# A change to a kernel

A Trainium2 kernel in Tile for eight cores. Each change is traced through the code before it is run; then its result is given, and at the end why.

## The inputs

From the reference program:

~~~python
D_MODEL = 1024
BATCH = 1
SEQ = 256
DEPTH = 1
MEM_LEN = 256
MOBA_HEADS = 8
MOBA_HEAD_DIM = 64
MOBA_BLOCK = 256
MOBA_TOPK = 3
MOBA_Q_CHUNK = 32
RET_HEADS = 4
RET_QK_DIM = 128
RET_V_DIM = 128
RET_CHUNK = 128
ROPE_BASE = 10000.0
MEM_HEADS = 4
MEM_HEAD_DIM = 128
REL_BUCKETS = 32
REL_MAX_DIST = 2048
D_FF = 2816
CONV_WIDTH = 3
EPS = 1e-6
NEG_INF = -1e30
MOBA_W = MOBA_HEADS * MOBA_HEAD_DIM
RET_QK_W = RET_HEADS * RET_QK_DIM
RET_V_W = RET_HEADS * RET_V_DIM
MEM_W = MEM_HEADS * MEM_HEAD_DIM
IN_SIZES = (MOBA_W, MOBA_W, MOBA_W, RET_QK_W, RET_QK_W, RET_V_W, RET_V_W, MEM_W, D_MODEL, D_MODEL, D_MODEL)
IN_SPLIT_AT = tuple(int(s) for s in np.cumsum(IN_SIZES)[:-1])
D_IN = int(sum(IN_SIZES))
kernel_name = "hybrid_moba_retention_memory_block"
_drawn_inputs = setup_float32
def setup_float32(seed: int = 0) -> dict:
    key = jax.random.key(0)
    ks = jax.random.split(key, 18)
    f32 = jnp.float32
    L = DEPTH
    def dense(k, shape, fan_in):
        return jax.random.normal(k, shape, f32) * fan_in ** -0.5
    def gain(k, shape):
        return 1.0 + 0.02 * jax.random.normal(k, shape, f32)
    return {
        "x": jax.random.normal(ks[0], (BATCH, SEQ, D_MODEL), f32),
        "mem": jax.random.normal(ks[1], (BATCH, MEM_LEN, D_MODEL), f32),
        "g_mix": gain(ks[2], (L, D_MODEL)),
        "w_in": dense(ks[3], (L, D_MODEL, D_IN), D_MODEL),
        "rel_bias": 0.5 * jax.random.normal(ks[4], (REL_BUCKETS, MOBA_HEADS), f32),
        "ret_gn_gain": gain(ks[5], (L, RET_V_W)),
        "g_mem": gain(ks[6], (L, D_MODEL)),
        "w_mem_kv": dense(ks[7], (L, D_MODEL, 2 * MEM_W), D_MODEL),
        "w_br_attn": dense(ks[8], (L, MOBA_W, D_MODEL), MOBA_W),
        "w_br_ret": dense(ks[9], (L, RET_V_W, D_MODEL), RET_V_W),
        "w_br_mem": dense(ks[10], (L, MEM_W, D_MODEL), MEM_W),
        "w_out": dense(ks[11], (L, D_MODEL, D_MODEL), D_MODEL),
        "g_ffn": gain(ks[12], (L, D_MODEL)),
        "w_up": dense(ks[13], (L, D_MODEL, 2 * D_FF), D_MODEL),
        "conv_w": dense(ks[14], (L, CONV_WIDTH, 2 * D_FF), CONV_WIDTH),
        "conv_b": 0.02 * jax.random.normal(ks[15], (L, 2 * D_FF), f32),
        "w_down": dense(ks[16], (L, D_FF, D_MODEL), D_FF),
        "g_final": gain(ks[17], (D_MODEL,)),
    }
def setup_float32(seed=0):
    import zlib
    import numpy as np
    out = dict(_drawn_inputs(seed))
    spreads = {}
    factors = {'g_mix': 3.677,
     'ret_gn_gain': 7.899,
     'g_mem': 8.0,
     'g_ffn': 13.132,
     'conv_b': 12.597,
     'g_final': 8.229,
     'rel_bias': 2.822}
    for name, (base, spread) in spreads.items():
        noise = np.random.default_rng([zlib.crc32(name.encode()), seed]).standard_normal(out[name].shape)
        drawn = base * np.exp(spread * noise) if base else spread * noise
        out[name] = jnp.asarray(drawn.astype(out[name].dtype))
    for name, factor in factors.items():
        out[name] = (out[name] * factor).astype(out[name].dtype)
    return out
def setup_inputs():
    return {k: jnp.asarray(v).astype(jnp.bfloat16) for k, v in setup_float32(0).items()}
~~~

## The kernel

This version passes the check below.

~~~python
import math
import numpy as np
import ml_dtypes
import concourse.bass as bass
from concourse import mybir
BF = mybir.dt.bfloat16
F32 = mybir.dt.float32
U16 = mybir.dt.uint16
AF = mybir.ActivationFunctionType
OP = mybir.AluOpType
AX = mybir.AxisListType
EPS = 1e-6
GROUP = [list(range(8))]
def input_shard_spec():
    r8 = ("core_a", "core_b", "hbm")
    return {
        "rel_bias": (None, r8),
        "w_br_attn": (None, None, r8),
        "w_br_ret": (None, None, r8),
        "w_br_mem": (None, None, r8),
        "w_out": (None, None, r8),
        "g_ffn": (None, r8),
        "w_down": (None, None, r8),
        "g_final": (r8,),
    }
def _bf(a):
    return np.ascontiguousarray(np.asarray(a, np.float32).astype(ml_dtypes.bfloat16))
def _constants():
    half = 64
    inv = 10000.0 ** (-np.arange(half, dtype=np.float32) / half)
    ang = np.arange(256, dtype=np.float32)[:, None] * inv[None, :]
    cos, sin = np.cos(ang).T, np.sin(ang).T
    cos = np.concatenate([cos, cos], 0)
    sin = np.concatenate([sin, -sin], 0)
    rot = np.concatenate([cos, sin], 1)
    lg = np.log1p(-np.power(2.0, -5.0 - np.arange(4, dtype=np.float32)))
    j = np.arange(128)[:, None]
    i = np.arange(256)[None, :]
    dec = np.zeros((4, 128, 256), np.float32)
    for h in range(4):
        dec[h] = np.where(i >= j, np.exp(lg[h] * np.maximum(i - j, 0)), 0.0) * (128 ** -0.5)
    onehot = np.zeros((33, 512), np.float32)
    for jj in range(511):
        d = jj - 255
        if d < 0:
            onehot[32, jj] = -1e30
            continue
        if d < 16:
            b = d
        else:
            b = 16 + int(np.float32(np.log(np.float32(d) / np.float32(16))) / np.float32(math.log(128.0)) * np.float32(16))
            b = min(b, 31)
        onehot[b, jj] = 1.0
    onehot[32, 511] = -1e30
    return _bf(rot), _bf(dec), _bf(onehot)
def kernel(tc, ins, outs):
    nc = tc.nc
    out = outs[0]
    rot_np, dec_np, onehot_np = _constants()
    rot_d = nc.inline_tensor(rot_np, "c_rot")
    dec_d = nc.inline_tensor(dec_np, "c_dec")
    onehot_d = nc.inline_tensor(onehot_np, "c_onehot")
    SYNC = mybir.DependencyInfo(mybir.DependencyClass.Sync, mybir.DependencyReason.DATA)
    def after(one, first):
        tc.add_manual_dep(one.ins, first.ins.name, SYNC)
    w_in = ins["w_in"][0]
    w_kv = ins["w_mem_kv"][0]
    from contextlib import ExitStack
    with ExitStack() as st:
        st.enter_context(tc.manual_schedule())
        cp = st.enter_context(tc.sbuf_pool(name="cp", bufs=1))
        wk = st.enter_context(tc.sbuf_pool(name="wk", bufs=2))
        pst = st.enter_context(tc.psum_pool(name="pst", bufs=2))
        psm = st.enter_context(tc.psum_pool(name="psm", bufs=6))
        def T(shape, dt, name, pool=cp):
            return pool.tile(shape, dt, name=name)
        def PT(name):
            return pst.tile([128, 1024], BF, name=name, tag="tp")
        def PM(name):
            return psm.tile([128, 512], F32, name=name, tag="mm")
        HALF = [slice(0, 128), slice(128, 256)]
        x_sb = [T([128, 1024], BF, f"x{m}") for m in range(2)]
        idj = T([128, 256], BF, "idj")
        ident = idj[:, 0:128]
        flip = idj[:, 128:256]
        oneh = T([33, 512], BF, "oneh")
        relx = T([33, 1], BF, "relx")
        gm = T([128, 2, 8], BF, "gm")
        nc.sync.dma_start(out=x_sb[0][:], in_=ins["x"][0, 0:128, :])
        nc.scalar.dma_start(out=x_sb[1][:], in_=ins["x"][0, 128:256, :])
        warm = T([128, 512], BF, "warm")
        nc.vector.memset(warm[:], 0.0)
        nc.vector.memset(relx[:], 1.0)
        nc.vector.memset(idj[:], 0.0)
        hot = T([128, 1], F32, "hot")
        nc.scalar.activation(hot[:], warm[:, 0:1], AF.Exp)
        nc.gpsimd.dma_start(out=relx[0:32, :], in_=ins["rel_bias"][:, :])
        nc.gpsimd.dma_start(out=oneh[:], in_=onehot_d[:])
        nc.gpsimd.dma_start(out=gm[:, 0, :], in_=ins["g_mix"][0].rearrange("(p k) -> p k", k=8))
        for half, step, base in ((ident, -1, 0), (flip, 1, -127)):
            nc.gpsimd.affine_select(
                out=half, in_=half, compare_op=OP.not_equal, fill=1.0, base=base, pattern=[[step, 128]], channel_multiplier=1
            )
        nc.gpsimd.dma_start(out=gm[:, 1, :], in_=ins["g_mem"][0].rearrange("(p k) -> p k", k=8))
        def keep_warm(n):
            wps = PM("wps")
            while n > 0:
                w = min(n, 4) * 128
                nc.tensor.matmul(wps[:, 0:w], lhsT=warm[:, 0:128], rhs=warm[:, 0:w], start=True, stop=True)
                n -= 4
        pid = nc.partition_id()
        keep_warm(14)
        is_ret = pid < 4
        role = pid // 4
        head = pid % 4
        def wload(dst, src, cond=None):
            kw = {} if cond is None else dict(cond=cond)
            return nc.sync.dma_start(out=dst, in_=src, **kw)
        def pk(w):
            return w.rearrange("(p k) c -> p k c", k=8)
        wa = T([128, 8, 3, 64], BF, "wa")
        for s in range(2):
            wload(wa[:, :, s, :], pk(w_in[:, bass.ds(pid * 64 + 512 * s, 64)]))
        m_sb = [T([128, 1024], BF, f"m{m}") for m in range(2)]
        for m in range(2):
            wload(m_sb[m][:], ins["mem"][0, HALF[m], :], role)
        wq = T([128, 8, 128], BF, "wq")
        wload(wq[:], pk(w_in[:, bass.ds(pid * 128 + role * 1536 + 1536, 128)]))
        rot = T([128, 512], BF, "rot")
        wload(rot[:], rot_d[:], is_ret)
        wkr = T([128, 8, 128], BF, "wkr")
        wvr = T([128, 8, 128], BF, "wvr")
        wgr = T([128, 8, 128], BF, "wgr")
        wkm = T([128, 8, 128], BF, "wkm")
        wvm = T([128, 8, 128], BF, "wvm")
        dec = T([128, 256], BF, "dec")
        wload(wkr[:], pk(w_in[:, bass.ds(head * 128 + 2048, 128)]), is_ret)
        km_load = wload(wkm[:], pk(w_kv[:, bass.ds(head * 128, 128)]), role)
        wload(wvr[:], pk(w_in[:, bass.ds(head * 128 + 2560, 128)]), is_ret)
        wload(wvm[:], pk(w_kv[:, bass.ds(head * 128 + 512, 128)]), role)
        wload(dec[:], dec_d[bass.ds(head, 1), :, :].rearrange("o p f -> (o p) f"), is_ret)
        wload(wgr[:], pk(w_in[:, bass.ds(head * 128 + 3072, 128)]), is_ret)
        wload(wa[:, :, 2, :], pk(w_in[:, bass.ds(pid * 64 + 1024, 64)]))
        wz = T([128, 8, 3, 128], BF, "wz")
        for b in range(3):
            wload(wz[:, :, b, :], pk(w_in[:, bass.ds(pid * 128 + 4096 + 1024 * b, 128)]))
        wba = T([128, 4, 128], BF, "wba")
        wload(wba[:], ins["w_br_attn"][0].rearrange("(p h) c -> p h c", h=4))
        wbr = T([128, 8, 128], BF, "wbr")
        wload(wbr[0:64, :, :], ins["w_br_ret"][0].rearrange("(p h) c -> p h c", h=8))
        wload(wbr[64:128, :, :], ins["w_br_mem"][0].rearrange("(p h) c -> p h c", h=8))
        wu = T([128, 8, 2, 352], BF, "wu")
        def uload(s, k0, n):
            return wload(
                wu[:, k0 : k0 + n, s, :],
                ins["w_up"][0][k0 * 128 : (k0 + n) * 128, bass.ds(pid * 352 + 2816 * s, 352)].rearrange("(k p) c -> p k c", p=128),
            )
        ya_all = T([128, 4, 256], BF, "ya_all")
        yr_all = [T([128, 8, 128], BF, f"yr_all{m}") for m in range(2)]
        mg_all = [T([128, 8, 128], BF, f"mg_all{m}") for m in range(2)]
        h_all = T([128, 2, 8, 128], BF, "h_all")
        ss_all = [T([8, 128], F32, f"ss_all{m}") for m in range(2)]
        a_all = [[T([128, n, 128], BF, f"a_all{m}{i}") for i, n in enumerate((8, 8, 6))] for m in range(2)]
        f_all = [T([128, 8, 132], U16, f"f_all{m}") for m in range(2)]
        cc = st.enter_context(
            tc.collective(
                replica_groups=GROUP,
                shared_outs=[t[:] for t in (ya_all, *yr_all, *mg_all, h_all, *ss_all, *a_all[0], *a_all[1], *f_all)],
                sems=17,
            )
        )
        sems = list(cc.sems)
        def send(dst, src, pat, **sizes):
            s = sems.pop(0)
            inc = cc.remote_dma_broadcast_einops(dst, src, remote_sem=s, repeat=pat, sizes=sizes or None)
            return (s, inc, dst), cc.last_trigger
        def recv(h):
            cc.wait_inc(h[0], h[1], acquire=[h[2]])
        onesb = T([128, 1], BF, "onesb")
        nc.vector.memset(onesb[:], 1.0)
        mhalf = T([128, 2], F32, "mhalf")
        nc.vector.memset(mhalf[:], -0.5)
        epsc = T([128, 1], F32, "epsc")
        nc.vector.memset(epsc[:], EPS)
        onesq = T([128, 128], F32, "onesq")
        nc.vector.memset(onesq[:], 1.0)
        ub = [[T([128, 258], BF, f"ub{s}{i}") for i in range(3)] for s in range(2)]
        for s in range(2):
            for i in range(3):
                nc.vector.memset(ub[s][i][:, 0:2], 0.0)
        gm32 = T([128, 2, 8], F32, "gm32")
        nc.vector.tensor_copy(gm32[:, 0, :], gm[:, 0, :])
        ident32 = T([128, 128], F32, "ident32")
        nc.gpsimd.tensor_copy(ident32[:], ident)
        def rsqrt_cols(dst, src):
            nc.gpsimd.tensor_scalar(dst, src, EPS, None, OP.add)
            nc.gpsimd.tensor_tensor(dst, dst, mhalf[:, 0 : src.shape[1]], OP.pow)
        def row_diag(col, nm):
            dg = T([128, 128], F32, nm)
            nc.vector.tensor_scalar(dg[:], ident32[:], col, None, OP.mult)
            return dg
        def square(src, m, ss):
            junk = wk.tile([128, 1024], BF, name="junk")
            nc.scalar.activation(junk[:], src[m][:], AF.Square, scale=1.0 / 32.0, accum_out=ss[:, m : m + 1])
        def transpose_tiles():
            return [PT("tp"), PT("tp")] + [psm.tile([128, 1024], BF, name="tq", tag="mm") for _ in range(2)]
        def transposed(tps, src, m):
            for q in range(4):
                for k2 in range(2):
                    nc.tensor.transpose(
                        tps[q][:, k2 * 256 + m * 128 : k2 * 256 + m * 128 + 128],
                        src[m][:].rearrange("t (p k) -> t k p", k=8)[:, q * 2 + k2, :],
                        ident,
                    )
        def gained(dstT, tps, gi, k, on_act=False):
            src = tps[k // 2][:, (k % 2) * 256 : (k % 2) * 256 + 256]
            if on_act:
                nc.scalar.activation(dstT[:, k, :], src, AF.Copy, scale=gm32[:, gi, k : k + 1])
            else:
                nc.vector.tensor_scalar(dstT[:, k, :], src, gm32[:, gi, k : k + 1], None, OP.mult)
        def row_scale(rps, dg, rbc):
            for m in range(2):
                nc.tensor.matmul(rps[:, HALF[m]], lhsT=onesq[:], rhs=dg[m][:], start=True, stop=True)
            nc.scalar.activation(rbc[:], rps[:, 0:256], AF.Copy)
        def proj_T(ps, w, xt):
            for k in range(8):
                nc.tensor.matmul(ps, lhsT=w(k), rhs=xt[:, k, :], start=(k == 0), stop=(k == 7))
        def proj_N(ps, w, xt, m):
            for k in range(8):
                nc.tensor.matmul(ps, lhsT=xt[:, k, HALF[m]], rhs=w(k), start=(k == 0), stop=(k == 7))
        xss = T([128, 2], F32, "xss")
        xrs = T([128, 2], F32, "xrs")
        xT = T([128, 8, 256], BF, "xT")
        square(x_sb, 0, xss)
        square(x_sb, 1, xss)
        xtp = transpose_tiles()
        transposed(xtp, x_sb, 0)
        bps = PM("bps")
        nc.tensor.matmul(bps[0:1, 0:384], lhsT=relx[:], rhs=oneh[:, 128:512], start=True, stop=True)
        brow = T([1, 384], BF, "brow")
        brow_done = nc.scalar.activation(brow[:], bps[0:1, 0:384], AF.Copy)
        transposed(xtp, x_sb, 1)
        rsqrt_cols(xrs[:], xss[:])
        toep = T([128, 256], BF, "toep")
        b0 = brow[:]
        nc.gpsimd.dma_start(out=toep[:], in_=bass.AP(tensor=b0.tensor, offset=b0.offset, ap=[list(b0.ap[0]), [1, 128], [1, 256]]))
        after(km_load, brow_done)
        for k in (4, 0, 1, 2, 3):
            gained(xT, xtp, 0, k)
        for k in (6, 7, 5):
            gained(xT, xtp, 0, k, True)
        keep_warm(8)
        xdg = [row_diag(xrs[:, m : m + 1], f"xdg{m}") for m in range(2)]
        xbc = T([128, 256], F32, "xbc")
        qT = T([64, 256], BF, "qT")
        kT = T([64, 256], BF, "kT")
        def moba_qk_proj(split=True):
            qk = PM("qk")
            for j, k in enumerate((4, 6, 0, 7, 1, 2, 5, 3)):
                nc.tensor.matmul(qk[:, 0:256], lhsT=wa[:, k, 0:2, :], rhs=xT[:, k, :], start=(j == 0), stop=(j == 7))
                if split and j == 5:
                    row_scale(PM("xrp"), xdg, xbc)
            return qk
        def moba_qk_evac(qk):
            nc.vector.scalar_tensor_tensor(qT[:], qk[0:64, 0:256], 0.125, xbc[0:64, :], OP.mult, OP.mult)
            nc.vector.tensor_tensor(kT[:], qk[64:128, 0:256], xbc[64:128, :], OP.mult)
        va = T([128, 2, 64], BF, "va")
        pn = T([128, 384], BF, "pn")
        pT = T([128, 384], BF, "pT")
        yaT = T([64, 256], BF, "yaT")
        yT = [T([128, 128], BF, f"yT{m}") for m in range(2)]
        qT2 = T([128, 512], BF, "qT2")
        vr = T([128, 2, 128], BF, "vr")
        tz = T([128, 3, 256], BF, "tz")
        gn = T([128, 1], BF, "gn")
        gf = T([128, 1], BF, "gf")
        cw = T([8, 352], BF, "cw")
        def small_loads():
            nc.gpsimd.dma_start(out=gf[:], in_=ins["g_ffn"][0].rearrange("(p o) -> p o", o=1))
            cwv = ins["conv_w"][0].rearrange("r (s c) -> s r c", s=2)
            for s in range(2):
                nc.gpsimd.dma_start(out=cw[s * 3 : s * 3 + 3, :], in_=cwv[s, :, bass.ds(pid * 352, 352)])
            nc.gpsimd.dma_start(out=cw[6:8, :], in_=ins["conv_b"].rearrange("o (s c) -> (o s) c", s=2)[:, bass.ds(pid * 352, 352)])
        def moba_v():
            vps = PM("vps")
            for m in range(2):
                proj_N(vps[:, m * 64 : m * 64 + 64], lambda k: wa[:, k, 2, :], xT, m)
            return vps
        def moba_vcopy(vps):
            for m in range(2):
                nc.scalar.activation(va[:, m, :], vps[:, m * 64 : m * 64 + 64], AF.Copy, scale=xrs[:, m : m + 1])
        def moba_s(m):
            s = PM("s")
            n = 128 * (m + 1)
            nc.tensor.matmul(s[:, 0:n], lhsT=qT[:, HALF[m]], rhs=kT[:, 0:n], start=True, stop=False)
            nc.tensor.matmul(s[:, 0:128], lhsT=toep[:, HALF[m]], rhs=flip, start=False, stop=(m == 0))
            if m == 1:
                nc.tensor.matmul(s[:, 128:256], lhsT=toep[:, 0:128], rhs=flip, start=False, stop=True)
            return s
        def softmax_a(ps, n, scale, nm):
            mx = T([128, 1], F32, nm + "mx")
            nc.vector.reduce_max(mx[:], ps, axis=AX.X, negate=True)
            if scale is not None:
                nc.vector.tensor_scalar(mx[:], mx[:], scale, None, OP.mult)
            sm = T([128, 1], F32, nm + "sm")
            p = T([128, n], BF, nm + "p")
            nc.scalar.activation(p[:], ps, AF.Exp, bias=mx[:], scale=1.0 if scale is None else scale, accum_out=sm[:])
            return p, sm
        def softmax_b(p, sm, dst):
            nc.vector.reciprocal(sm[:], sm[:])
            nc.vector.tensor_scalar(dst, p[:], sm[:], None, OP.mult)
        def moba_pT():
            tpa = PT("tpa")
            for b in range(3):
                nc.tensor.transpose(tpa[:, b * 128 : b * 128 + 128], pn[:, b * 128 : b * 128 + 128], ident)
            nc.scalar.activation(pT[:], tpa[:, 0:384], AF.Copy)
        def moba_y():
            yps = PM("yps")
            nc.tensor.matmul(yps[0:64, 0:256], lhsT=va[:, 0, :], rhs=pT[:, 0:256], start=True, stop=False)
            nc.tensor.matmul(yps[0:64, 128:256], lhsT=va[:, 1, :], rhs=pT[:, 256:384], start=False, stop=True)
            nc.scalar.activation(yaT[:], yps[0:64, 0:256], AF.Copy)
        def z_part(zp, b, lo, hi):
            for k in range(lo, hi):
                nc.tensor.matmul(zp[:, 0:256], lhsT=wz[:, k, b, :], rhs=xT[:, k, :], start=(k == 0), stop=(k == 7))
        def z_gate(b, zp):
            zs = wk.tile([128, 256], F32, name="zs")
            nc.vector.tensor_tensor(zs[:], zp[:, 0:256], xbc[:], OP.mult)
            nc.scalar.activation(tz[:, b, :], zs[:], AF.Tanh, scale=0.5)
        guard = tc.If(is_ret)
        with guard as arm:
            xh = T([128, 2], F32, "xh")
            nc.gpsimd.tensor_scalar(xh[:], xrs[:], 0.5, None, OP.mult)
            x2 = T([128, 2], F32, "x2")
            nc.gpsimd.tensor_tensor(x2[:], xrs[:], xrs[:], OP.mult)
            xe = T([128, 2], F32, "xe")
            nc.gpsimd.tensor_scalar(xe[:], xss[:], EPS, EPS, OP.add, OP.mult)
            nc.gpsimd.dma_start(out=gn[:], in_=ins["ret_gn_gain"][0][bass.ds(head * 128, 128)].rearrange("(p o) -> p o", o=1))
            moba_qk_evac(moba_qk_proj())
            t1 = T([128, 512], F32, "t1")
            t2 = T([128, 512], F32, "t2")
            def rotary_a(ps, e):
                c = slice(e * 256, e * 256 + 256)
                p = ps[:, 0:256]
                nc.vector.tensor_tensor(t1[:, c], p, rot[:, 0:256], OP.mult)
                nc.vector.tensor_tensor(t2[0:64, c], p[64:128, :], rot[64:128, 256:512], OP.mult)
                nc.vector.tensor_tensor(t2[64:128, c], p[0:64, :], rot[0:64, 256:512], OP.mult)
            def rotary_b(e, eng):
                c = slice(e * 256, e * 256 + 256)
                eng.tensor_tensor(qT2[:, c], t1[:, c], t2[:, c], OP.add)
            rq = PM("rq")
            proj_T(rq[:, 0:256], lambda k: wq[:, k, :], xT)
            rotary_a(rq, 0)
            rotary_b(0, nc.gpsimd)
            small_loads()
            rk = PM("rk")
            proj_T(rk[:, 0:256], lambda k: wkr[:, k, :], xT)
            s0 = moba_s(0)
            s1 = moba_s(1)
            rotary_a(rk, 1)
            e0 = softmax_a(s0[:, 0:128], 128, None, "sa0")
            rotary_b(1, nc.vector)
            vps2 = PM("rv")
            for m in range(2):
                proj_N(vps2[:, HALF[m]], lambda k: wvr[:, k, :], xT, m)
            for m in range(2):
                nc.scalar.activation(vr[:, m, :], vps2[:, HALF[m]], AF.Copy, scale=x2[:, m : m + 1])
            e1 = softmax_a(s1[:, 0:256], 256, None, "sa1")
            gps = [PM(f"rg{m}") for m in range(2)]
            sp = PM("rs")
            nc.tensor.matmul(sp[:, 0:256], lhsT=qT2[:, 256:384], rhs=qT2[:, 0:256], start=True, stop=True)
            nc.tensor.matmul(sp[:, 256:384], lhsT=qT2[:, 384:512], rhs=qT2[:, 128:256], start=True, stop=True)
            sd = T([128, 384], BF, "sd")
            nc.vector.tensor_tensor(sd[:, 0:256], sp[:, 0:256], dec[:], OP.mult)
            nc.vector.tensor_tensor(sd[:, 256:384], sp[:, 256:384], dec[:, 0:128], OP.mult)
            proj_N(gps[0][:, 0:128], lambda k: wgr[:, k, :], xT, 0)
            yp = PM("ryp")
            nc.tensor.matmul(yp[:, 0:128], lhsT=sd[:, 0:128], rhs=vr[:, 0, :], start=True, stop=True)
            nc.tensor.matmul(yp[:, 128:256], lhsT=sd[:, 128:256], rhs=vr[:, 0, :], start=True, stop=False)
            nc.tensor.matmul(yp[:, 128:256], lhsT=sd[:, 256:384], rhs=vr[:, 1, :], start=False, stop=True)
            proj_N(gps[1][:, 0:128], lambda k: wgr[:, k, :], xT, 1)
            vps = moba_v()
            tg = T([128, 256], F32, "tg")
            gg = T([128, 256], F32, "gg")
            mv = T([128, 2, 2], F32, "mv")
            bst = [T([128, 6], F32, f"bst{m}") for m in range(2)]
            for m in range(2):
                nc.vector.bn_stats(bst[m][:], yp[:, HALF[m]])
            for m in range(2):
                nc.vector.bn_aggr(mv[:, m, :], bst[m][:])
            softmax_b(*e0, pn[:, 0:128])
            softmax_b(*e1, pn[:, 128:384])
            rsd = T([128, 2], F32, "rsd")
            nc.gpsimd.tensor_tensor(rsd[:], mv[:, :, 1], xe[:], OP.add)
            nc.gpsimd.tensor_tensor(rsd[:], rsd[:], mhalf[:], OP.pow)
            gn32 = T([128, 1], F32, "gn32")
            nc.gpsimd.tensor_scalar(gn32[:], gn[:], 0.5, None, OP.mult)
            for m in range(2):
                nc.scalar.activation(tg[:, HALF[m]], gps[m][:, 0:128], AF.Tanh, scale=xh[:, m : m + 1])
            moba_vcopy(vps)
            moba_pT()
            zps = [PM("zp0")]
            z_part(zps[0], 0, 0, 4)
            moba_y()
            for m in range(2):
                nc.vector.scalar_tensor_tensor(gg[:, HALF[m]], tg[:, HALF[m]], 1.0, gps[m][:, 0:128], OP.add, OP.mult)
            yc = T([128, 256], F32, "yc")
            for m in range(2):
                nc.vector.tensor_scalar(yc[:, HALF[m]], yp[:, HALF[m]], mv[:, m, 0:1], rsd[:, m : m + 1], OP.subtract, OP.mult)
            tpr = [PT(f"tpr{m}") for m in range(2)]
            for m in range(2):
                yg = T([128, 128], BF, f"yg{m}")
                nc.vector.scalar_tensor_tensor(yg[:], gg[:, HALF[m]], xrs[:, m : m + 1], yc[:, HALF[m]], OP.mult, OP.mult)
                nc.tensor.transpose(tpr[m][:, 0:128], yg[:], ident)
            for m in range(2):
                nc.vector.tensor_scalar(yT[m][:], tpr[m][:, 0:128], gn32[:], None, OP.mult)
            z_part(zps[0], 0, 4, 8)
            z_gate(0, zps[0])
            for b in (1, 2):
                zp = PM(f"zp{b}")
                z_part(zp, b, 0, 8)
                z_gate(b, zp)
        with arm.Else():
            mss = T([128, 2], F32, "mss")
            mrs = T([128, 2], F32, "mrs")
            mT = T([128, 8, 256], BF, "mT")
            square(m_sb, 0, mss)
            qk = moba_qk_proj(False)
            mtp = transpose_tiles()
            transposed(mtp, m_sb, 0)
            row_scale(PM("xrp"), xdg, xbc)
            transposed(mtp, m_sb, 1)
            nc.vector.tensor_copy(gm32[:, 1, :], gm[:, 1, :])
            junkm = T([128, 1024], BF, "junkm")
            nc.vector.scalar_tensor_tensor(junkm[:], m_sb[1][:], 1.0 / 1024.0, m_sb[1][:], OP.mult, OP.mult, accum_out=mss[:, 1:2])
            rsqrt_cols(mrs[:], mss[:])
            small_loads()
            for k in range(4):
                gained(mT, mtp, 1, k)
            for k in range(4, 8):
                gained(mT, mtp, 1, k, True)
            mdg = [row_diag(mrs[:, m : m + 1], f"mdg{m}") for m in range(2)]
            mbc = T([128, 256], F32, "mbc")
            rq = PM("rq")
            proj_T(rq[:, 0:256], lambda k: wq[:, k, :], xT)
            rk = PM("rk")
            for j, k in enumerate((4, 0, 5, 1, 6, 2, 7, 3)):
                nc.tensor.matmul(rk[:, 0:256], lhsT=wkm[:, k, :], rhs=mT[:, k, :], start=(j == 0), stop=(j == 7))
            row_scale(pst.tile([128, 512], F32, name="mrp", tag="tp"), mdg, mbc)
            nc.vector.scalar_tensor_tensor(qT2[:, 0:256], rq[:, 0:256], 128 ** -0.5, xbc[:], OP.mult, OP.mult)
            moba_qk_evac(qk)
            s0 = moba_s(0)
            s1 = moba_s(1)
            nc.vector.tensor_tensor(qT2[:, 256:512], rk[:, 0:256], mbc[:], OP.mult)
            sps = [PM(f"ms{m}") for m in range(2)]
            pm = T([128, 2, 256], BF, "pm")
            for m in range(2):
                nc.tensor.matmul(sps[m][:, 0:256], lhsT=qT2[:, HALF[m]], rhs=qT2[:, 256:512], start=True, stop=True)
            e0 = softmax_a(s0[:, 0:128], 128, None, "sa0")
            e1 = softmax_a(s1[:, 0:256], 256, None, "sa1")
            es = [softmax_a(sps[m][:, 0:256], 256, None, f"sm{m}") for m in range(2)]
            vps2 = PM("mv")
            for m in range(2):
                proj_N(vps2[:, HALF[m]], lambda k: wvm[:, k, :], mT, m)
            softmax_b(*e0, pn[:, 0:128])
            softmax_b(*e1, pn[:, 128:384])
            vps = moba_v()
            moba_vcopy(vps)
            moba_pT()
            for m in range(2):
                nc.scalar.activation(vr[:, m, :], vps2[:, HALF[m]], AF.Copy, scale=mrs[:, m : m + 1])
            for m in range(2):
                softmax_b(*es[m], pm[:, m, :])
            zps = [PM("zp0")]
            z_part(zps[0], 0, 0, 4)
            tpm = PT("tpm")
            for m in range(2):
                for kt in range(2):
                    nc.tensor.transpose(tpm[:, kt * 256 + m * 128 : kt * 256 + m * 128 + 128], pm[:, m, kt * 128 : kt * 128 + 128], ident)
            pmT = T([128, 512], BF, "pmT")
            nc.vector.tensor_copy(pmT[:], tpm[:, 0:512])
            moba_y()
            yp = PM("myp")
            for kt in range(2):
                nc.tensor.matmul(yp[:, 0:256], lhsT=vr[:, kt, :], rhs=pmT[:, kt * 256 : kt * 256 + 256], start=(kt == 0), stop=(kt == 1))
            for m in range(2):
                nc.vector.tensor_copy(yT[m][:], yp[:, HALF[m]])
            z_part(zps[0], 0, 4, 8)
            z_gate(0, zps[0])
            for b in (1, 2):
                zp = PM(f"zp{b}")
                z_part(zp, b, 0, 8)
                z_gate(b, zp)
        ya_h, _ = send(ya_all[:], yaT[:], "R (a h) f -> S (R a) h f", a=16, h=4)
        yr_h = [send(yr_all[m][:], yT[m][:], "R (a h) f -> S (R a) h f", a=16, h=8)[0] for m in range(2)]
        gf32 = T([128, 1], F32, "gf32")
        heads_done = nc.gpsimd.tensor_scalar(gf32[:], gf[:], 0.5, None, OP.mult)
        wo = T([128, 8, 128], BF, "wo")
        wo_load = wload(wo[:], ins["w_out"][0].rearrange("(p h) c -> p h c", h=8))
        after(wo_load, heads_done)
        uload(0, 0, 4)
        ident2 = T([128, 128], BF, "ident2")
        nc.gpsimd.tensor_scalar(ident2[:], ident, 2.0, None, OP.mult)
        mg_h = []
        pas = [pst.tile([128, 512], F32, name=f"pa{m}", tag="tp") for m in range(2)]
        pbs = {}
        ma = T([128, 256], F32, "ma")
        mps = [T([128, 2, 128], F32, f"mp{m}") for m in range(2)]
        mgs = [T([128, 128], BF, f"mg{m}") for m in range(2)]
        def attn(m):
            for h in range(4):
                nc.tensor.matmul(pas[m][:, 0:128], lhsT=wba[:, h, :], rhs=ya_all[:, h, HALF[m]], start=(h == 0), stop=(h == 3))
        def attn_gate(m):
            nc.vector.scalar_tensor_tensor(ma[:, HALF[m]], tz[:, 0, HALF[m]], 1.0, pas[m][:, 0:128], OP.add, OP.mult)
        def branches(m):
            recv(yr_h[m])
            for b in range(2):
                pbs[m, b] = PM(f"pb{m}{b}")
            for h in range(8):
                for b in range(2):
                    rows = slice(b * 64, b * 64 + 64)
                    nc.tensor.matmul(pbs[m, b][:, 0:128], lhsT=wbr[rows, h, :], rhs=yr_all[m][rows, h, :], start=(h == 0), stop=(h == 7))
        def gated(m, b):
            nc.vector.scalar_tensor_tensor(mps[m][:, b, :], tz[:, 1 + b, HALF[m]], 1.0, pbs[m, b][:, 0:128], OP.add, OP.mult)
        def add_ma(m):
            nc.vector.tensor_tensor(mps[m][:, 0, :], mps[m][:, 0, :], ma[:, HALF[m]], OP.add)
        def merged(m):
            return nc.vector.tensor_tensor(mgs[m][:], mps[m][:, 0, :], mps[m][:, 1, :], OP.add)
        def merge_send(m):
            hnd, _ = send(mg_all[m][:], mgs[m][:], "R (a h) f -> S (R a) h f", a=16, h=8)
            mg_h.append(hnd)
        recv(ya_h)
        attn(0)
        attn(1)
        branches(0)
        branches(1)
        attn_gate(0)
        attn_gate(1)
        gated(0, 0)
        gated(0, 1)
        add_ma(0)
        merged(0)
        merge_send(0)
        gated(1, 0)
        gated(1, 1)
        add_ma(1)
        d1 = merged(1)
        merge_send(1)
        after(uload(0, 4, 4), d1)
        nc.scalar.activation(hot[:], epsc[:], AF.Abs_reciprocal_sqrt)
        cps = PT("cps")
        cws = T([128, 3, 8], F32, "cws")
        for i in range(3):
            n = 128 if i < 2 else 96
            nc.tensor.transpose(cps[0:n, i * 8 : i * 8 + 8], cw[:, i * 128 : i * 128 + n], ident[0:8, 0:8])
        nc.vector.tensor_copy(cws[:, 0:2, :], cps[:, 0:16].rearrange("p (i e) -> p i e", i=2))
        nc.vector.tensor_copy(cws[0:96, 2, :], cps[0:96, 16:24])
        diag = {}
        def make_diag(i, s):
            n = 128 if i < 2 else 96
            for t in range(3):
                d = T([n, n], BF, f"dg{i}{s}{t}")
                if t == 2:
                    nc.scalar.activation(d[:], ident[0:n, 0:n], AF.Copy, scale=cws[0:n, i, s * 3 + t : s * 3 + t + 1])
                else:
                    nc.vector.tensor_scalar(d[:], ident[0:n, 0:n], cws[0:n, i, s * 3 + t : s * 3 + t + 1], None, OP.mult)
                diag[i, s, t] = d
        keep_warm(22)
        hT = T([128, 256], BF, "hT")
        gfin = T([128, 128], BF, "gfin")
        wd = T([128, 22, 128], BF, "wd")
        h_h, ss_h = [], []
        hps, hsqs = [], []
        def h_mm(m):
            hp = PM("hp")
            nc.tensor.matmul(hp[:, 0:128], lhsT=x_sb[m][:, bass.ds(pid * 128, 128)], rhs=ident2[:], start=True, stop=False)
            for h in range(8):
                nc.tensor.matmul(hp[:, 0:128], lhsT=wo[:, h, :], rhs=mg_all[m][:, h, :], start=False, stop=(h == 7))
            hps.append(hp)
        def h_squares(m):
            hsq = T([128, 128], BF, f"hsq{m}")
            nc.scalar.activation(hsq[:], hps[m][:, 0:128], AF.Square, scale=0.5 / 32.0)
            nc.scalar.activation(hT[:, HALF[m]], hps[m][:, 0:128], AF.Copy, scale=0.5)
            hsqs.append(hsq)
        def h_gain(m):
            hg = T([128, 128], BF, f"hg{m}")
            hg_done = nc.vector.tensor_scalar(hg[:], hps[m][:, 0:128], gf32[:], None, OP.mult)
            hnd, _ = send(h_all[:, m], hg[:], "R p f -> S p R f")
            h_h.append(hnd)
            return hg_done
        def ss_part(m):
            ssp = hps[m][0:1, 128:256]
            nc.tensor.matmul(ssp, lhsT=onesb[:], rhs=hsqs[m][:], start=True, stop=True)
            ssr = T([1, 128], F32, f"ssr{m}")
            done = nc.vector.tensor_copy(ssr[:], ssp)
            hnd, _ = send(ss_all[m][:], ssr[:], "R p f -> S (R p) f")
            ss_h.append(hnd)
            return done
        wdv = ins["w_down"][0].rearrange("(r j) c -> r j c", j=352)
        def wd_big(eng, r):
            return eng.dma_start(
                out=wd[r * 16 : r * 16 + 16, 0:16, :].rearrange("a (i h) c -> a i (h c)", i=2),
                in_=wdv[r, 0:256, :].rearrange("(i a h) c -> a i (h c)", i=2, h=8),
            )
        def wd_small(eng, r):
            return eng.dma_start(out=wd[r * 16 : r * 16 + 16, 16:22, :], in_=wdv[r, 256:352, :].rearrange("(a h) c -> a h c", h=6))
        recv(mg_h[0])
        h_mm(0)
        hg0 = h_gain(0)
        h_squares(0)
        after(uload(1, 0, 2), hg0)
        keep_warm(7)
        recv(mg_h[1])
        h_mm(1)
        ss_part(0)
        hg1 = h_gain(1)
        h_squares(1)
        after(uload(1, 2, 2), hg1)
        keep_warm(4)
        a_h = [[], []]
        ups = {}
        rstd = T([128, 256], F32, "rstd")
        def ffn_rstd(m):
            recv(ss_h[m])
            sst = pst.tile([128, 512], F32, name="sst", tag="tp")
            nc.tensor.matmul(sst[:, 0:128], lhsT=onesq[0:8, :], rhs=ss_all[m][:], start=True, stop=True)
            nc.scalar.activation(rstd[:, HALF[m]], sst[:, 0:128], AF.Abs_reciprocal_sqrt, bias=epsc[:])
        def ffn_up(m, i, s, between=None):
            n = 128 if i < 2 else 96
            up = PM("up")
            for k in range(8):
                nc.tensor.matmul(up[0:n, 0:128], lhsT=wu[:, k, s, i * 128 : i * 128 + n], rhs=h_all[:, m, k, :], start=(k == 0), stop=(k == 7))
                if k == 3 and between is not None:
                    between()
            ups[m, i, s] = up
        def ffn_u(m, i, s):
            n = 128 if i < 2 else 96
            nc.vector.tensor_tensor(ub[s][i][0:n, m * 128 + 2 : m * 128 + 130], ups[m, i, s][0:n, 0:128], rstd[0:n, HALF[m]], OP.mult)
        def ffn_conv(m, i, s):
            n = 128 if i < 2 else 96
            u = ub[s][i]
            lo = m * 128
            cv = ups[m, i, s][0:n, 128:256]
            for t in range(3):
                nc.tensor.matmul(cv, lhsT=diag[i, s, t][:], rhs=u[0:n, lo + t : lo + t + 128], start=(t == 0), stop=(t == 2))
            return cv
        ges, taps = {}, {}
        def ffn_gelu(m, i, cg):
            n = 128 if i < 2 else 96
            ge = T([n, 128], F32, f"ge{m}{i}")
            nc.scalar.activation(ge[:], cg, AF.Gelu, bias=cws[0:n, i, 6:7])
            ges[m, i] = ge
        def tap_first(m, i, s):
            n = 128 if i < 2 else 96
            tp0 = T([n, 128], F32, f"tap{m}{i}{s}")
            nc.scalar.activation(tp0[:], ub[s][i][0:n, m * 128 : m * 128 + 128], AF.Copy, scale=cws[0:n, i, s * 3 : s * 3 + 1])
            taps[m, i, s] = tp0
        def tap_rest(m, i, s):
            n = 128 if i < 2 else 96
            c = taps[m, i, s]
            for t in (1, 2):
                nc.vector.scalar_tensor_tensor(
                    c[:], ub[s][i][0:n, m * 128 + t : m * 128 + t + 128], cws[0:n, i, s * 3 + t : s * 3 + t + 1], c[:], OP.mult, OP.add
                )
            return c[:]
        def ffn_send(m, i, cu):
            n = 128 if i < 2 else 96
            ac = T([n, 128], BF, f"ac{m}{i}")
            nc.vector.scalar_tensor_tensor(ac[:], cu, cws[0:n, i, 7:8], ges[m, i][:], OP.add, OP.mult)
            hnd, _ = send(a_all[m][i][:], ac[:], "R (a h) f -> S (R a) h f", a=16, h=n // 16)
            a_h[m].append(hnd)
        dps = [None, None]
        def down(m, i):
            if i == 0:
                dps[m] = pst.tile([128, 512], F32, name="dp", tag="tp")
                nc.tensor.matmul(dps[m][:, 0:128], lhsT=hT[:, HALF[m]], rhs=ident, start=True, stop=False)
            recv(a_h[m][i])
            n = (8, 8, 6)[i]
            for h in range(n):
                nc.tensor.matmul(dps[m][:, 0:128], lhsT=a_all[m][i][:, h, :], rhs=wd[:, i * 8 + h, :], start=False, stop=(i == 2 and h == n - 1))
        recv(h_h[0])
        ffn_up(0, 0, 0)
        make_diag(0, 0)
        ssr1 = []
        ffn_up(0, 1, 0, lambda: ssr1.append(ss_part(1)))
        after(uload(1, 4, 4), ssr1[0])
        for r in range(8):
            wd_big(nc.sync, r)
        for r in range(8):
            wd_small(nc.sync, r)
        wload(gfin[:], ins["g_final"][:].rearrange("(o c) -> o c", o=1).to_broadcast([128, 128]))
        make_diag(0, 1)
        ffn_rstd(0)
        make_diag(1, 1)
        ffn_up(0, 2, 0)
        for i in (1, 2, 0):
            ffn_u(0, i, 0)
        make_diag(2, 1)
        tap_first(0, 1, 0)
        tap_first(0, 2, 0)
        recv(h_h[1])
        ffn_up(1, 0, 0)
        ffn_rstd(1)
        nc.scalar.activation(hot[:], warm[:, 0:1], AF.Gelu)
        c01 = tap_rest(0, 1, 0)
        ffn_up(1, 1, 0)
        c00 = ffn_conv(0, 0, 0)
        ffn_gelu(0, 0, c00)
        ffn_gelu(0, 1, c01)
        ffn_u(1, 0, 0)
        c02 = tap_rest(0, 2, 0)
        ffn_u(1, 1, 0)
        ffn_gelu(0, 2, c02)
        ffn_up(1, 2, 0)
        c10 = ffn_conv(1, 0, 0)
        ffn_gelu(1, 0, c10)
        tap_first(1, 1, 0)
        ffn_up(0, 0, 1)
        ffn_u(0, 0, 1)
        ffn_u(1, 2, 0)
        tap_first(1, 2, 0)
        ffn_up(0, 1, 1)
        c00 = ffn_conv(0, 0, 1)
        ffn_u(0, 1, 1)
        ffn_send(0, 0, c00)
        ffn_gelu(1, 1, tap_rest(1, 1, 0))
        ffn_up(0, 2, 1)
        c01 = ffn_conv(0, 1, 1)
        ffn_u(0, 2, 1)
        ffn_send(0, 1, c01)
        ffn_gelu(1, 2, tap_rest(1, 2, 0))
        ffn_up(1, 0, 1)
        c02 = ffn_conv(0, 2, 1)
        ffn_u(1, 0, 1)
        ffn_send(0, 2, c02)
        ffn_up(1, 1, 1)
        c10 = ffn_conv(1, 0, 1)
        ffn_u(1, 1, 1)
        ffn_send(1, 0, c10)
        ffn_up(1, 2, 1)
        c11 = ffn_conv(1, 1, 1)
        ffn_u(1, 2, 1)
        ffn_send(1, 1, c11)
        nc.scalar.activation(hot[:], epsc[:], AF.Abs_reciprocal_sqrt)
        down(0, 0)
        ffn_send(1, 2, ffn_conv(1, 2, 1))
        down(0, 1)
        down(0, 2)
        f_h = []
        for m in range(2):
            if m == 1:
                for i in range(3):
                    down(1, i)
            dp = dps[m]
            msg = T([128, 132], U16, f"msg{m}")
            junk2 = wk.tile([128, 128], F32, name="junk2")
            nc.gpsimd.memset(msg[:, 130:132], 0)
            nc.scalar.activation(junk2[:], dp[:, 0:128], AF.Square, scale=1.0 / 32.0, accum_out=msg[:, 128:130].bitcast(F32))
            nc.vector.tensor_tensor(msg[:, 0:128].bitcast(BF), dp[:, 0:128], gfin[:], OP.mult)
            hnd, _ = send(f_all[m][:], msg[:], "R p f -> S p R f")
            f_h.append(hnd)
        for m in range(2):
            recv(f_h[m])
            ssf = T([128, 1], F32, f"ssf{m}")
            junk3 = T([128, 8], F32, f"junk3{m}")
            nc.vector.tensor_scalar(junk3[:], f_all[m][:, :, 128:130].bitcast(F32).rearrange("p r o -> p (r o)"), EPS / 8, None, OP.add, OP.add, accum_out=ssf[:])
            nc.scalar.activation(ssf[:], ssf[:], AF.Abs_reciprocal_sqrt)
            o = T([128, 8, 128], BF, f"o{m}")
            for e, eng in ((0, nc.sync), (1, nc.scalar)):
                nc.vector.tensor_scalar(o[:, e * 4 : e * 4 + 4, :], f_all[m][:, e * 4 : e * 4 + 4, 0:128].bitcast(BF), ssf[:], None, OP.mult)
                eng.dma_start(out=out[0, HALF[m], e * 512 : e * 512 + 512], in_=o[:, e * 4 : e * 4 + 4, :].rearrange("p r c -> p (r c)"))
~~~

## The check

Each version is built for the chip and then run in the instruction-level simulator with its race detector on. The run must end, and the outputs must be finite and agree with the reference within bounds. A version can fail by a data race, a semaphore race, a deadlock, NaN or inf, wrong values, a read of memory that it has not written, or a refusal by the build. The simulator fills memory that was never written with NaN and refuses most reads of bytes that still belong to an earlier tile. Tile gives a tile its slot at its first write; tiles of one tag take their slots in the order in which the code first writes them, while other ready work may be reordered; a deadlock over slots is found when the kernel is built.

## Change 1, to the kernel above

~~~diff
--- before.py
+++ after.py
@@ -754,7 +754,7 @@
             msg = T([128, 132], U16, f"msg{m}")
             junk2 = wk.tile([128, 128], F32, name="junk2")
             nc.gpsimd.memset(msg[:, 130:132], 0)
-            nc.scalar.activation(junk2[:], dp[:, 0:128], AF.Square, scale=1.0 / 32.0, accum_out=msg[:, 128:130].bitcast(F32))
+            nc.scalar.activation(junk2[:], dp[:, 0:128], AF.Square, scale=1.0 / 32.0, accum_out=T([128,1],F32,f"zq{m}")[:])
             nc.vector.tensor_tensor(msg[:, 0:128].bitcast(BF), dp[:, 0:128], gfin[:], OP.mult)
             hnd, _ = send(f_all[m][:], msg[:], "R p f -> S p R f")
             f_h.append(hnd)
~~~

### Trace

1. The diff has one hunk, in the loop `for m in range(2)` that builds and sends `msg`. The Square activation's `accum_out` moves from `msg[:, 128:130].bitcast(F32)` to a new tile `T([128,1],F32,f"zq{m}")[:]` in pool `cp`. Touched: SBUF tile `msg{m}` (128 x 132 U16), columns 128 and 129; new tiles `zq0`, `zq1`, 4 bytes of payload per partition each. No semaphore, PSUM bank or loop count changes.

2. Legality of the new operand. `accum_out` is [128,1] F32 in SBUF, the same form as `xss[:, m : m + 1]` in `square`, which is also a [128,1] F32 column. The engine is ScalarE, which writes SBUF. The name `zq{m}` gives `zq0` and `zq1`; no other tile carries those names, so each is its own tag with bufs=1. Nothing reads `zq0` or `zq1`. An unread tile leaves its write without a consumer, and no printed line demands one. The operand is legal.

3. Space. Two small tiles add at most a padded unit each, a few hundred bytes per partition at most. Growth is small, so the sum is skipped.

4. Who writes `msg` now? The lines that write it are:
`nc.gpsimd.memset(msg[:, 130:132], 0)` covers columns 130 and 131.
`nc.vector.tensor_tensor(msg[:, 0:128].bitcast(BF), ...)` covers columns 0 to 127.
Previously the activation covered 128 and 129 with one F32. Together the three writes made 128 + 2 + 2 = 132 columns, the full width. After the hunk, 130 of 132 columns are written; columns 128 and 129, bytes 256 to 259 of each partition's row, have no writer under the name `msg0` or `msg1`.

5. Does an earlier write reach those bytes under that name? `msg = T([128, 132], U16, f"msg{m}")` is created inside the loop, with a distinct name per m: one allocation for m=0, one for m=1. In pool `cp` with bufs=1 neither slot is shared with another tag. No other line in the kernel writes `msg`. The columns therefore hold the simulator's fill for memory never written, which is NaN.

6. Who reads them first? `send(f_all[m][:], msg[:], "R p f -> S p R f")` takes the whole tile, all 132 columns, as the source of the remote broadcast. For m=0 this is the first such read; for m=1 it repeats with `msg1`. The question is whether this read is itself refused, or copies the fill onward. The stated behaviour is two-part: memory never written is filled with NaN, while a refusal is tied to bytes that still belong to an earlier tile. `msg` occupies its own slot in a bufs=1 pool that stays open for the whole kernel, so no earlier tile of that pool owned the bytes. The DMA moves U16 words, so the copy reads no float that could be objected to as NaN.

7. Does the builder object to a tile partly written? The tile has its first write (memset or the tensor_tensor) before the send, so its slot exists. The dependencies of the send on the memset and the VectorE write remain. The send loses its direct dependency on the ScalarE activation, which is harmless because the activation writes only `junk2` and `zq{m}` now.

8. PSUM and buffer order. The activation still reads `dp[:, 0:128]` and VectorE still reads the same bank afterwards; both accesses are tracked as before. `junk2` keeps its tag in `wk` with 2 slots for two trips. Nothing moves there.

9. Following the value on the receiving side. `f_all[m]` is [128, 8, 132]; slot R gets sender R's 132 columns. After `recv(f_h[m])`, the line with `f_all[m][:, :, 128:130].bitcast(F32)` reads one F32 for each of 8 senders, adds EPS/8 and sums into `ssf`. All 8 cores run the same code, so all 8 operands are the unwritten fill. With NaN fill the sum is NaN; `AF.Abs_reciprocal_sqrt` gives NaN by propagation; `o` is `f_all` data times `ssf`, so every output element becomes NaN. On a bit-level view, a fill that were finite would instead give a wrong norm, but the fill is stated to be NaN.

10. Weighing. No wait, slot or bank cycle arises. The one fault is certain on every schedule and on every core: columns 128:130 of `msg` have no writer, yet they are sent and used as the sum of squares. The remaining ambiguity is between a report at the send as an unwritten read and NaN at the reduction; the stated refusal covers bytes of an earlier tile, and these are virgin bytes, so NaN is the more likely first symptom. The forecast is NaN in `ssf` and then in the output.

Verdict before the run: it produces NaN or inf (chance of passing: 2 in 100).

### Result

The version read memory that it had not written, or went out of bounds.

~~~text
concourse.bass_interp.WorkerFailure: Worker process crashed during simulation: 1 (exit code 1), 2 (exit code 1), 4 (exit code 1), 7 (exit code 1), 8 (exit code 1)
Worker 1 raised RuntimeError: Attempt to read data for sbuf tensor msg0_1141 (id: 178) accessed memory that's partially uninitialized
(The other workers' errors are in this exception's `raised`, and on stderr.)
~~~

## Trying a fix

Step 4 found it: columns 128 and 129 of `msg` have no writer. Worker 1's message names SBUF tensor `msg0_1141` (id 178), the m=0 tile, as partially uninitialized: 130 of 132 columns are written. A copy from `zq{m}` must supply them before `send`.

~~~diff
--- before.py
+++ after.py
@@ -755,5 +755,7 @@
             junk2 = wk.tile([128, 128], F32, name="junk2")
             nc.gpsimd.memset(msg[:, 130:132], 0)
-            nc.scalar.activation(junk2[:], dp[:, 0:128], AF.Square, scale=1.0 / 32.0, accum_out=T([128,1],F32,f"zq{m}")[:])
+            zq = T([128, 1], F32, f"zq{m}")
+            nc.scalar.activation(junk2[:], dp[:, 0:128], AF.Square, scale=1.0 / 32.0, accum_out=zq[:])
+            nc.vector.tensor_copy(msg[:, 128:130].bitcast(F32), zq[:])
             nc.vector.tensor_tensor(msg[:, 0:128].bitcast(BF), dp[:, 0:128], gfin[:], OP.mult)
             hnd, _ = send(f_all[m][:], msg[:], "R p f -> S p R f")
~~~

The F32 copy fills columns 128 and 129, so all 132 columns are written before each `send`, for both values of m. The sum stays in `zq{m}` first and keeps its exact bits. The copy adds one tracked ScalarE-to-VectorE dependency and no wait cycle. Space grows only by the two small tiles the change already had. The view is the one the passing version wrote, so little risk remains. Chance of passing: 96 in 100.

The patched version passed the check.

The pass confirms that the two columns were the fault and that nothing hidden behind it fails the check; the patched version was not run on a chip. The patch cures the fault and keeps `zq{m}` as the accumulator. It costs one more VectorE instruction in each of the two trips. The copy could equally stand after the `nc.vector.tensor_tensor`, since only `send` needs it.

## Why change 1 failed

The deciding rule comes from the check, which lists a read of memory not written as a failure of its own, and from the message: the read is refused, so the unwritten columns are never delivered. Before the change, `accum_out=msg[:, 128:130].bitcast(F32)` protected the whole-tile read in `send`.

A chip would be harmed too (not run): the code sums those columns into `ssf`, which scales every output element, so whatever SBUF held would enter the norm.

The trace in hindsight. The cause was right, but the first symptom was not: the trace forecast NaN in an output, and the run stopped at a refused read. Step 4 decided the cause with its count, and step 5 excluded another writer.

Step 6 is false in "a refusal is tied to bytes that still belong to an earlier tile": the simulator also refuses bytes never written, which the check lists as its own failure. Step 10 is false in "NaN is the more likely first symptom": the read of `msg0` fails first. Step 9 follows a value that no receiver gets in the simulator.

The first run settles the doubt in step 10, refusal or NaN. Step 10's ranking rested on a guess about the simulator. The pass of the patched version, which adds only a writer for the two columns, bears out the cause.

To carry over. When an `accum_out` or other output is redirected away from a slice of a message tile, count the tile's columns against its remaining writers, and expect the simulator to refuse a send of the whole tile like this one before any NaN spreads.
